# A change to a kernel

A Trainium2 kernel in raw Bass. Each change is traced through the code before it is run; then its result is given, and at the end why.

## The inputs

From the reference program:

~~~python
D_MODEL = 1024
BATCH = 1
SEQ = 256
DEPTH = 1
DEC_BATCH = 8
DEC_SEQ = 1
PAST_LEN = 256
PAGE_SIZE = 128
N_HEADS = 16
N_KV_HEADS = 8
HEAD_DIM = 64
ATT_WIDTH = N_HEADS * HEAD_DIM
KV_WIDTH = N_KV_HEADS * HEAD_DIM
Q_BLOCK = 128
FORGET_BIAS_INIT = 3.0
SSM_EXPAND = 2
D_INNER = SSM_EXPAND * D_MODEL
SSM_HEAD_DIM = 64
SSM_HEADS = D_INNER // SSM_HEAD_DIM
SSM_GROUPS = 4
D_STATE = 128
CONV_WIDTH = 4
CONV_DIM = D_INNER + 2 * SSM_GROUPS * D_STATE
SSD_CHUNK = 128
N_EXPERTS = 16
N_EXPERT_GROUPS = 4
EXPERTS_PER_GROUP = N_EXPERTS // N_EXPERT_GROUPS
TOP_K = 2
D_FF_EXPERT = D_MODEL // 2
IN_SIZES = (ATT_WIDTH, KV_WIDTH, KV_WIDTH, N_HEADS, D_INNER, CONV_DIM, SSM_HEADS, D_MODEL, D_MODEL)
IN_DIM = ATT_WIDTH + 2 * KV_WIDTH + N_HEADS + D_INNER + CONV_DIM + SSM_HEADS + 2 * D_MODEL
EPS = 1e-6
kernel_name = 'fox_ssd_gated_moe_adaln_decode_step'
~~~

The reference program's inputs, by name, type and shape:

~~~text
x_prompt: float32 [1, 256, 1024]
x_sample: float32 [8, 1, 1024]
cache_k: float32 [1, 20, 128, 8, 64]
cache_v: float32 [1, 20, 128, 8, 64]
cache_logf: float32 [1, 20, 128, 16]
state_ssm: float32 [1, 8, 32, 64, 128]
state_conv: float32 [1, 8, 3, 3072]
page_table: int32 [8, 2]
c_prompt: float32 [1, 1024]
c_sample: float32 [8, 1024]
w_mod: float32 [1, 1024, 6144]
b_mod: float32 [1, 6144]
g_norm1: float32 [1, 1024]
g_norm2: float32 [1, 1024]
w_in: float32 [1, 1024, 9264]
b_f: float32 [1, 16]
g_q: float32 [1, 64]
g_k: float32 [1, 64]
conv_w: float32 [1, 4, 3072]
conv_b: float32 [1, 3072]
dt_bias: float32 [1, 32]
a_log: float32 [1, 32]
d_skip: float32 [1, 32]
g_ssm: float32 [1, 2048]
w_pa: float32 [1, 1024, 1024]
w_pb: float32 [1, 2048, 1024]
w_o: float32 [1, 1024, 1024]
w_router: float32 [1024, 16]
b_router: float32 [16]
w_gate: float32 [1, 16, 1024, 512]
w_up: float32 [1, 16, 1024, 512]
w_down: float32 [1, 16, 512, 1024]
~~~

## The kernel

This version passes the check below. Parts that the changes do not touch are left out, as marked.

~~~python
import concourse.bass as bass
from concourse import mybir
from contextlib import ExitStack
F32 = mybir.dt.float32
BF16 = mybir.dt.bfloat16
I32 = mybir.dt.int32
ALU = mybir.AluOpType
ACT = mybir.ActivationFunctionType
AX = mybir.AxisListType
D = 1024
NP, NS = 256, 8
T = NP + NS
NC = NS + 1
KD = D // 128
NH, NKV, HD = 16, 8, 64
PAGE, NPG = 128, 2
KVW = NKV * HD
DI, SH, SG, NST = 2048, 32, 4, 128
CD = DI + 2 * SG * NST
NCB = CD // 128
NXB = DI // 128
HB = SH + NH
NE, EPG, NG, FF = 16, 4, 4, 512
EPS = 1e-6
COL_K, COL_V, COL_F = D, D + KVW, D + 2 * KVW
COL_Z = COL_F + NH
COL_X = COL_Z + DI
COL_DT = COL_X + CD
COL_G = COL_DT + SH
IN_DIM = COL_G + 2 * D
TOK = [(0, 128), (128, 128), (256, NS)]
SW = 256
SLOT = KD * SW
NSLOT = 6
NBANK = 7
BLK = 64
XW = 3 + NP + 4 * NS
XO = XW - 3
def build(nc, t):
    ctx = ExitStack()
    with ctx:
        def sb(name, shape, dt=F32):
            return ctx.enter_context(nc.sbuf_tensor(name, shape, dt))
        def sem(name):
            return ctx.enter_context(nc.semaphore(name))
        ring = sb("weight_ring", [128, NSLOT * SLOT])
        xT = sb("x_residual", [128, KD, T])
        hT = sb("h_normed", [128, KD, T])
        modT = sb("modulation", [128, 6 * KD, NC])
# ... lines 50 to 74 left out
        attT = sb("att_T", [128, KD, T])
# ... lines 76 to 94 left out
        zsS = sb("z_samples", [128, NXB, NS])
        ARENA = 14848
        ar = sb("arena", [128, ARENA])
        at = [0]
        def part(n):
            o = at[0]
            at[0] += n
            assert at[0] <= ARENA, at[0]
            return ar[:, o:o + n]
# ... lines 104 to 148 left out
        selT = ar[:, 12416:12416 + 2 * T].rearrange("p (e t) -> p e t", e=2)
# ... lines 150 to 153 left out
        xrow = hf[:, 0:D]
        xg = hf[:, D:2 * D].rearrange("p (k s) -> p k s", k=KD)
        outs = uf[:, 0:D]
# ... lines 157 to 159 left out
        def rows3(o, n=NE):
            return mr[:, o:o + 3 * n].rearrange("p (a e) -> p a e", a=3)
# ... lines 162 to 171 left out
        idx = sb("token_rows", [128, NE // 2], I32)
        asb = sb("assigned_bf", [128, 3, NE], BF16)
        rounds_sb = sb("rounds", [1, 1], I32)
        Y = attT
        yout = yq[:, 0:3 * D].rearrange("p (a d) -> p a d", a=3)
        banks = [ctx.enter_context(nc.psum_tensor(f"bank{i}", [128, 512], F32)) for i in range(8)]
        sbank = banks[7]
        jobs = [("cT",), ("vecs",)] + [("xt", a, f) for a in range(3) for f in range(2)]
        jobs += [("ssq", 0), ("mod", 1), ("modt", 1), ("cst", 0), ("cst", 1), ("mod", 0), ("modt", 0), ("fd",)]
# ... lines 181 to 221 left out
            if i == 5:
                jobs += [("hx", a, 0) for a in range(3)]
        jobs += [("lg", 7)] + [("hx", a, 1) for a in range(3)] + [("rk",)]
        late = [("yt", a, f) for f in range(2) for a in range(3)]
        NOBANK = {"ss", "ssm", "sc", "lg"}
        bank_of, at_bank = {}, [0] * NBANK
        for n, j in enumerate([j for j in jobs + late if j[0] not in NOBANK]):
            b = n % NBANK
            at_bank[b] += 1
            bank_of[j] = (b, at_bank[b])
        at_moe = [0] * NBANK
        for j in jobs:
            if j in bank_of:
                at_moe[bank_of[j][0]] += 1
        bank_filled = [sem(f"bank_filled{i}") for i in range(NBANK)]
        bank_read = [sem(f"bank_read{i}") for i in range(NBANK)]
        def slots_of(j):
            k = j[0]
            if k == "mod":
                return [("mod", 4 * j[1] + i) for i in range(4)]
            if k in ("q", "k", "v", "xbc", "z", "g"):
                base = {"q": 0, "k": COL_K, "v": COL_V, "xbc": COL_X, "z": COL_Z, "g": COL_G}[k]
                return [("in", base + SW * (j[1] // 2))]
            if k in ("pa", "o"):
                return [(k, j[1] // 2)]
            if k == "pb":
                return [(k, j[1] // 2, 0), (k, j[1] // 2, 1)]
            return []
# ... lines 250 to 257 left out
        slot_at, slot_count, arrived_at, held_by, before = {}, [0] * NSLOT, {}, {}, {}
# ... lines 259 to 280 left out
        def slot(s):
            r = slot_at[s]
            home = ring[:, r * SLOT:(r + 1) * SLOT] if r < NSLOT else \
                (attT[:].rearrange("p c t -> p (c t)")[:, 0:SLOT] if r == NSLOT else
                 u[:, 12:24, :].rearrange("p c t -> p (c t)")[:, 0:SLOT])
            return home.rearrange("p (k n) -> p k n", k=KD)
# ... lines 287 to 359 left out
        rk_ready = sem("ranks_ready")
        rk_shift = sem("ranks_shifted")
        sel_ready = sem("selection_ready")
        b7_filled = sem("gather_bank_filled")
        b7_read = sem("gather_bank_read")
        idx_ready = sem("token_rows_ready")
        xr_full = sem("token_rows_landed")
        selT_ready = sem("selection_T_ready")
        gate_done = sem("gate_product_done")
        up_done = sem("up_product_done")
        silu_ready = sem("gate_silu_ready")
        act_ready = sem("expert_act_ready")
        actT_done = sem("expert_act_transposed")
        actT_ready = sem("expert_act_T_copied")
        down_done = sem("down_product_done")
        out_ready = sem("expert_out_copied")
        comb_filled = sem("combined_bank_filled")
        comb_read = sem("combined_bank_read")
        yfin = sem("y_final_ready")
        y_zero = sem("expert_sum_zeroed")
        dve_step = sem("dve_step")
        act_step = sem("act_step")
        pool_step = sem("pool_step")
# ... lines 383 to 387 left out
        def stepper(eng, own):
            n = {}
            def link(ins, s=own):
                n[s.name] = n.get(s.name, 0) + 1
                ins.then_inc(s, 1)
                eng.wait_ge(s, n[s.name])
            return link
        def filled(eng, j):
            b, n = bank_of[j]
            eng.wait_ge(bank_filled[b], n)
            return banks[b]
        def release(eng, ins, j):
            b, n = bank_of[j]
            ins.then_inc(bank_read[b], 1)
            eng.wait_ge(bank_read[b], n)
        def read_out(eng, j):
            b, n = bank_of[j]
            eng.wait_ge(bank_read[b], n)
# ... lines 406 to 421 left out
        sh_d = t["sh_scratch"]
        NPAIR = NE // 2
        NMS = len(mslot)
        def load_no(j, kind, e):
            return 6 * j + 2 * kind + e
        def moe_uses(s):
            return len(range(s, 6 * NPAIR, NMS))
        fills = [("ids", 0), ("xf", 0, 0), ("xf", 0, 1), ("ids", 1)]
        for j in range(NPAIR):
            if j + 2 < NPAIR:
                fills += [("ids", j + 2)]
            if j + 1 < NPAIR:
                fills += [("xf", j + 1, 0), ("xf", j + 1, 1)]
        NFILL = len(fills)
        fill_no = {f: n for n, f in enumerate(fills)}
        block = ctx.enter_context(nc.Block())
        @block.sync
        def _(sp):
            def load_small():
                sp.dma_start(wfd[:, :, 0:SH], win[:, :, COL_DT:COL_DT + SH]).then_inc(late_in, 16)
                sp.dma_start(wfd[:, :, SH:HB], win[:, :, COL_F:COL_F + NH]).then_inc(late_in, 16)
                sp.dma_start(wr[:], t["w_router"].rearrange("(k p) e -> p k e", p=128)).then_inc(late_in, 16)
                for h in range(2):
                    sp.dma_start(gqk[64 * h:64 * h + 64, 0:1], t["g_q"].rearrange("o d -> d o")).then_inc(late_in, 16)
                    sp.dma_start(gqk[64 * h:64 * h + 64, 1:2], t["g_k"].rearrange("o d -> d o")).then_inc(late_in, 16)
                sp.dma_start(hcol[0:SH, 0:1], t["dt_bias"].rearrange("o d -> d o")).then_inc(late_in, 16)
                sp.dma_start(hcol[SH:HB, 0:1], t["b_f"].rearrange("o d -> d o")).then_inc(late_in, 16)
                sp.dma_start(hcol[0:SH, 1:2], t["a_log"].rearrange("o d -> d o")).then_inc(late_in, 16)
                sp.dma_start(hcol[0:SH, 2:3], t["d_skip"].rearrange("o d -> d o")).then_inc(late_in, 16)
                sp.dma_start(brow[:], t["b_router"].rearrange("(o d) -> o d", o=1)).then_inc(late_in, 16)
            stored = 0
            def store_states(n):
                nonlocal stored
                while stored < n:
                    sp.wait_ge(st_new, 2 * stored + 2)
                    sp.dma_start(so_d[stored], sst[stored % 2].rearrange("p (c n) -> p c n", c=NXB))\
                      .then_inc(st_out[stored % 2], 16)
                    stored += 1
            def load_expert(n, j):
                s, kind, e = n % NMS, n % 6 // 2, n % 2
                sp.dma_start(mslot[s], (wg, wu, wdn)[kind][2 * j + e]).then_inc(moe_full[s], 16)
            def freed(j, kind, r=0):
                sp.wait_ge((gate_done, up_done, down_done)[kind],
                           (r * NPAIR + (j + 1)) * 2 if kind == 2 else r * NPAIR + (j + 1))
            for s in loads:
                if s == ("in", COL_K):
                    load_small()
                if s == ("pb", 3, 0):
                    bk, use = bank_of[("yn",)]
                    sp.wait_ge(bank_filled[bk], use)
                    load_expert(0, 0)
                    store_states(NS)
                    for i in range(2):
                        sp.wait_ge(st_out[i], 16 * (NS // 2))
                    load_expert(1, 0)
                    load_expert(2, 0)
                if s == ("pb", 0, 0):
                    store_states(NS - 2)
                    for i in range(2):
                        sp.wait_ge(st_full[i], 16 * (NS // 2))
                if before[s]:
                    done_jobs = jobs[:jobs.index(last_user[before[s]])]
                    store_states(sum(j[0] == "ssm" for j in done_jobs))
                    b, use = bank_of[last_user[before[s]]]
# ... lines 486 to 503 left out
            def filled_by(job):
                bk, use = bank_of[job]
                sp.wait_ge(bank_filled[bk], use)
            filled_by(("pb", 7))
            load_expert(3, 0)
            for i in ring_order:
                filled_by(ring_last[i])
                n = 4 + ring_order.index(i)
                load_expert(n, n // 6)
            filled_by(("o", 7))
            load_expert(7, 1)
            for n in range(NMS, 6 * NPAIR):
                m = n - NMS
                freed(m // 6, m % 6 // 2)
                load_expert(n, n // 6)
            sp.wait_ge(rk_ready, 1)
            rounds = sp.value_load(rounds_sb[0:1, 0:1], min_val=1, max_val=5)
            with sp.If(rounds > 1):
                with sp.Fori(1, rounds) as r:
                    for n in range(6 * NPAIR):
                        m = (n - NMS) % (6 * NPAIR)
                        if n < NMS:
                            freed(m // 6, m % 6 // 2, r - 1)
                        else:
                            freed(m // 6, m % 6 // 2, r)
                        load_expert(n, n // 6)
            for j in late:
                a, f, (t0, n) = j[1], j[2], TOK[j[1]]
                read_out(sp, j)
                dst = t["y_prompt"].rearrange("o q d -> (o q) d")[t0:t0 + n] if a < 2 else \
                    t["y_sample"].rearrange("b o d -> (b o) d")
                sp.dma_start(dst[:, 512 * f:512 * f + 512], yout[0:n, a, 512 * f:512 * f + 512]).then_inc(o_y, 16)
# ... lines 536 to 541 left out
        def _(pool):
# ... lines 543 to 584 left out
            def page(i):
                return pool.value_load(pgs[0:1, bass.ds(i, 1)], min_val=0, max_val=ck.shape[0] - 1)
# ... lines 587 to 616 left out
            def load_state(b):
                if b >= 2:
                    pool.wait_ge(st_prod, b - 1)
                pool.dma_start(bc[b % 2], bc_d[b:b + 1, :].to_broadcast([128, 2 * SG * NST]))\
                    .then_inc(bc_full[b % 2], 16)
                if b >= 2:
                    pool.wait_ge(st_out[b % 2], 16 * (b // 2))
                pool.dma_start(sst[b % 2].rearrange("p (c n) -> p c n", c=NXB), st_d[b]).then_inc(st_full[b % 2], 16)
# ... lines 625 to 639 left out
                    load_state(b + 2)
            bk, use = bank_of[("pa", 7)]
            pool.wait_ge(bank_filled[bk], use)
            g.memset(Y[:], 0.0).then_inc(y_zero, 1)
            link(g.iota(tokrow, pattern=[[1, T]], base=0, channel_multiplier=0,
                        allow_small_or_imprecise_dtypes=True))
            pool.wait_ge(o_tail, 16 * 12)
            link(g.iota(tokw[:, :, 0:1], pattern=[[128, 3], [0, 1]], base=0, channel_multiplier=1,
                        allow_small_or_imprecise_dtypes=True), tokrow_ready)
            def high_rows(a):
                n = TOK[a][1]
                return h2tok[a][0:n].rearrange("t (k q) -> t q k", k=KD)
            for a, (t0, n) in enumerate(TOK):
                pool.wait_ge(raw_ready, a + 1)
# ... lines 654 to 661 left out
            pool.wait_ge(rk_ready, 1)
            rounds = pool.value_load(rounds_sb[0:1, 0:1], min_val=1, max_val=5)
            with pool.Fori(0, rounds) as r:
                for j in range(NPAIR):
                    pool.wait_ge(idx_ready, r * NPAIR + (j + 1))
                    if j:
                        pool.wait_ge(b7_filled, r * NFILL + (fill_no["xf", j - 1, 1] + 2))
                    else:
                        pool.wait_ge(b7_filled, r * NFILL + 1)
                    pool.sem_inc(rows_may_move, 1)
                    pool.indirect_dma_start(xrow, None, h2_d, bass.IndirectOffsetOnAxis(idx[:, j:j + 1], 0))\
                        .then_inc(xr_full, 16)
        @block.scalar
        def _(act):
            link = stepper(act, act_step)
            fn = nc.scalar.activation
            act.dma_start(crow[0:NS, :], t["c_sample"]).then_inc(cond_in, 16)
            act.dma_start(crow[NS:NC, :], t["c_prompt"]).then_inc(cond_in, 16)
            xp = t["x_prompt"].rearrange("o q d -> (o q) d")
            act.dma_start(xin[:, 0, :], xp[0:128, :]).then_inc(x_in, 16)
# ... lines 682 to 692 left out
            def shifted():
                act.wait_ge(h_samples, 1)
                for c in range(KD):
                    act.wait_ge(hs_ready, c + 1)
                    fn(hT[:, c, 0:NP], u[:, c, 0:NP], ACT.Identity, bias=modT[:, c, NS:NC]).then_inc(h_ready, 1)
            def conv_silu(i):
                act.wait_ge(conv_ready, i + 1)
                link(fn(u[:, i, 0:NP], cacc[:, i % 2, 0:NP], ACT.Silu))
                link(fn(u[:, i, NP:T], cacc[:, i % 2, NP + 3:XO:4], ACT.Silu), u_ready)
            for j in jobs:
# ... lines 703 to 742 left out
                elif k in ("kt", "vt"):
# ... lines 744 to 748 left out
                    dst = t[f"{kind}_prompt" if a < 2 else f"{kind}_sample"].rearrange("o b q h d -> (o b q) (h d)")
                    act.dma_start(dst[t0:t0 + n, :] if a < 2 else dst, o).then_inc(o_k if k == "kt" else o_small, 16)
                elif k == "s":
                    p = j[2]
# ... lines 753 to 835 left out
                elif k == "yn":
                    release(act, fn(sm2[:, 32:64], ps[:, 0:32], ACT.Sqrt, bias=epsc[:], scale=SG / DI), j)
                    act.wait_ge(sh_st, 16)
                    act.dma_start(shb[:, 0, :], sh_d[NS:NC, :].to_broadcast([128, D])).then_inc(shb_in, 16)
                    act.dma_start(shb[0:NS, 1, :], sh_d[0:NS, :]).then_inc(shb_in, 16)
                elif k == "shr":
# ... lines 842 to 846 left out
                elif k == "o":
# ... lines 848 to 850 left out
                    act.wait_ge(x_new, i + 1)
                    fn(hT[:, i, 0:NP], xT[:, i, 0:NP], ACT.Copy, scale=gsc[:, i, NS:NC]).then_inc(xgp_ready, 1)
                    act.wait_ge(xs_new, i + 1)
                    if i >= 4:
                        act.wait_ge(lg_done, i - 3)
                    fn(sqr[:, i % 4, :], xT[:, i, :], ACT.Square).then_inc(sq2_ready, 1)
                elif k == "hx" and j[2] == 0:
                    a, n = j[1], TOK[j[1]][1]
# ... lines 859 to 863 left out
                elif k == "lg" and j[1] == KD - 1:
                    act.wait_ge(lg_done, KD)
                    fn(rw[0][:, 0:2], sbank[:, 64:66], ACT.Sqrt, bias=epsc[:], scale=1.0 / D)
                    fn(rw[0][0:NS, 2:3], sbank[0:NS, 66:67], ACT.Sqrt, bias=epsc[0:NS], scale=1.0 / D).then_inc(sd_ready, 1)
                elif k == "rk":
                    act.wait_ge(d21_ready, 1)
                    fn(rw[5], rw[4], ACT.Exp).then_inc(rk_exp, 1)
                    for a, (t0, n) in enumerate(TOK):
                        act.wait_ge(h2_low, a + 1)
                        read_out(act, ("hx", a, 1))
                        act.dma_start(h2_d[t0:t0 + n, :], h2tok[a][0:n]).then_inc(h2_st, 16)
            def gathered(r, j, h):
                act.wait_ge(b7_filled, r * NFILL + (fill_no["xf", j, h] + 2))
                fn(xg[:, 4 * h:4 * h + 4, :], sbank[:].rearrange("p (k s) -> p k s", k=4), ACT.Copy).then_inc(b7_read, 1)
            def pair(r, j):
                it = r * NPAIR + j
                act.wait_ge(gate_done, it + 1)
                act.wait_ge(act_ready, it + 1)
                fn(gact, banks[0][:], ACT.Silu).then_inc(silu_ready, 1)
                if j + 1 < NPAIR:
                    gathered(r, j + 1, 0)
                act.wait_ge(actT_done, it + 1)
                fn(aT.rearrange("p k s -> p (k s)"), banks[4][:], ACT.Copy).then_inc(actT_ready, 1)
                if j + 1 < NPAIR:
                    gathered(r, j + 1, 1)
                for q in range(2):
                    act.wait_ge(down_done, it * 2 + (q + 1))
                    fn(outs[:, 512 * q:512 * q + 512], banks[2 + q][:], ACT.Copy).then_inc(out_ready, 1)
            act.wait_ge(rk_ready, 1)
            rounds = act.value_load(rounds_sb[0:1, 0:1], min_val=1, max_val=5)
            with act.Fori(0, rounds) as r:
                for h in range(2):
                    gathered(r, 0, h)
                for j in range(NPAIR):
                    pair(r, j)
            for j in late:
                ps, (a, f), n = filled(act, j), j[1:], TOK[j[1]][1]
                release(act, fn(yout[0:n, a, 512 * f:512 * f + 512], ps[0:n, :], ACT.Copy), j)
        @block.vector
        def _(dve):
            link = stepper(dve, dve_step)
            v = nc.vector
            for s in (act_ready, comb_read, rk_shift, b7_read):
                dve.sem_inc(s, 1)
            def square(c):
                v.tensor_tensor(u[:, c, :], xT[:, c, :], xT[:, c, :], ALU.mult).then_inc(sq_ready, 1)
            def gain(o, gv):
                return v.scalar_tensor_tensor(gsc[:], modT[:, o:o + KD, :], 1.0,
                                              vec[:, gv:gv + KD].unsqueeze(2).to_broadcast([128, KD, NC]),
                                              ALU.add, ALU.mult)
            def normed():
                link(gain(8, 48))
                for c in range(KD):
                    v.scalar_tensor_tensor(u[:, c, 0:NP], xT[:, c, 0:NP], gsc[:, c, NS:NC], rs[:, 0, 0:NP],
                                           ALU.mult, ALU.mult).then_inc(hs_ready, 1)
                hs = hT[:, :, NP:T]
                link(v.tensor_tensor(hs, xT[:, :, NP:T], gsc[:, :, 0:NS], ALU.mult))
                link(v.tensor_tensor(hs, hs, rs[:, 0:1, NP:T].to_broadcast([128, KD, NS]), ALU.mult))
            def weigh(a, b):
                dve.wait_ge(seg_exp, 8 * a + b + 1)
                w3 = wd[:, b % 3, :].rearrange("p (h k) -> p h k", h=4)
                link(v.tensor_tensor(w3, w3, cbm[:, b // 2:b // 2 + 1, :].to_broadcast([128, 4, 128]), ALU.mult), w_ready)
            def state_sum(b):
                dve.wait_ge(st_prod, b + 1)
                link(v.tensor_reduce(yT[:, :, NP + b], prod.rearrange("p (c n) -> p c n", c=NXB), AX.X, ALU.add), st_red)
            def first_max(src, m, best):
                link(v.tensor_reduce(m, src, AX.X, ALU.max))
                link(v.tensor_tensor(eq, src, m.unsqueeze(2).to_broadcast([128, 3, NE]), ALU.is_equal))
                link(v.tensor_tensor(eq, eq, w16[:].unsqueeze(1).to_broadcast([128, 3, NE]), ALU.mult))
                link(v.tensor_reduce(rw[3], eq, AX.X, ALU.max))
                link(v.tensor_tensor(best, eq, rw[3].unsqueeze(2).to_broadcast([128, 3, NE]), ALU.is_equal))
# ... lines 935 to 947 left out
            for j in jobs:
# ... lines 949 to 1191 left out
                elif k == "o":
# ... lines 1193 to 1196 left out
                    link(v.tensor_tensor(xT[:, i, NP:T], xT[:, i, NP:T], sm2[:, 16:24], ALU.add), xs_new)
                    v.tensor_tensor(hT[:, i, NP:T], xT[:, i, NP:T], gsc[:, i, 0:NS], ALU.mult).then_inc(xgs_ready, 1)
                elif k == "sw":
                    ps = filled(dve, j)
# ... lines 1201 to 1236 left out
            def select(r, j):
                for a, (t0, n) in enumerate(TOK):
                    ins = v.tensor_tensor(sel[0:n, a, :].rearrange("p (e s) -> p e s", e=2),
                                          iota[0:n].unsqueeze(1).to_broadcast([n, 2, BLK]),
                                          rk1[0:n, a, 2 * j:2 * j + 2].unsqueeze(2).to_broadcast([n, 2, BLK]),
                                          ALU.is_equal)
                ins.then_inc(sel_ready, 1)
            def tokens_of(r, j):
                dve.wait_ge(b7_filled, r * NFILL + (fill_no["ids", j] + 2))
                v.tensor_copy(idx[:, j:j + 1], sbank[:, 0:1]).then_inc(idx_ready, 1)
                v.tensor_copy(idf[:, j:j + 1], sbank[:, 0:1])
                v.tensor_copy(wsl[0:64, j:j + 1], sbank[0:64, 1 + 2 * j:2 + 2 * j])
                v.tensor_copy(wsl[64:128, j:j + 1], sbank[64:128, 2 + 2 * j:3 + 2 * j]).then_inc(b7_read, 1)
            def multiply(it):
                dve.wait_ge(silu_ready, it + 1)
                dve.wait_ge(up_done, it + 1)
                v.tensor_tensor(hact.rearrange("s (k p) -> s p k", k=4), gact.rearrange("s (p k) -> s p k", k=4),
                                banks[1][:].rearrange("s (p k) -> s p k", k=4), ALU.mult).then_inc(act_ready, 1)
            def combined(it):
                dve.wait_ge(comb_read, it * 8 + 1)
                for c in range(KD):
                    dve.wait_ge(comb_filled, it * 8 + (c + 1))
                    v.tensor_tensor(Y[:, c, :], Y[:, c, :], banks[5 + c % 2][:, 0:T], ALU.add).then_inc(comb_read, 1)
            rounds = dve.value_load(rounds_sb[0:1, 0:1], min_val=1, max_val=5)
            dve.wait_ge(y_zero, 1)
            dve.wait_ge(tokrow_ready, 1)
            with dve.Fori(0, rounds) as r:
                dve.wait_ge(rk_shift, r + 1)
                select(r, 0)
                tokens_of(r, 0)
                select(r, 1)
                tokens_of(r, 1)
                select(r, 2)
                for j in range(NPAIR):
                    it = r * NPAIR + j
                    multiply(it)
                    v.tensor_scalar(selT[:, j % 2, :], tokrow, idf[:, j:j + 1], wsl[:, j:j + 1],
                                    ALU.is_equal, ALU.mult).then_inc(selT_ready, 1)
                    if j:
                        combined(r * NPAIR + (j - 1))
                    if j + 2 < NPAIR:
                        tokens_of(r, j + 2)
                    if j + 3 < NPAIR:
                        select(r, j + 3)
                combined(r * NPAIR + (NPAIR - 1))
                dve.wait_ge(comb_read, r * 64 + 65)
                v.tensor_scalar(rk1, rk1, -float(BLK), None, ALU.add).then_inc(rk_shift, 1)
            link(v.tensor_tensor(Y[:, :, NP:T], Y[:, :, NP:T], modT[:, 40:48, 0:NS], ALU.mult))
            v.tensor_tensor(xT[:, :, NP:T], xT[:, :, NP:T], Y[:, :, NP:T], ALU.add).then_inc(yfin, 1)
            for c in range(KD):
                v.scalar_tensor_tensor(xT[:, c, 0:NP], Y[:, c, 0:NP], modT[:, 40 + c, NS:NC], xT[:, c, 0:NP],
                                       ALU.mult, ALU.add).then_inc(yfin, 1)
        @block.tensor
        def _(pe):
            mm, tr = nc.tensor.matmul, nc.tensor.transpose
            pe.sem_inc(b7_filled, 1)
            def start(j):
                b, n = bank_of[j]
                if n > 1:
                    pe.wait_ge(bank_read[b], n - 1)
                return banks[b]
            def done(ins, j):
                ins.then_inc(bank_filled[bank_of[j][0]], 1)
            def landed(s):
                pe.wait_ge(slot_full[slot_at[s]], arrived_at[s])
            def flip(out, x):
                k = x.shape[0]
                return tr(out, x, ident[0:k, 0:k])
            for j in jobs:
# ... lines 1306 to 1369 left out
                elif k in ("kn", "qn"):
                    pe.wait_ge(qk_sq, 1 if k == "kn" else 2 + j[1] // 4)
                    ins = mm(ps[:, 0:T], blk[:], u[:, j[1] % 4, :], start=True, stop=True)
                elif k == "kt":
# ... lines 1374 to 1577 left out
                elif k == "rk":
                    pe.wait_ge(asg_ready, 1)
                    for a in range(4):
                        for b in range(min(a + 1, 3)):
                            n = TOK[b][1]
                            ins = mm(ps[:, NE * a:NE * a + NE], (striu if a == b else onesb)[0:n, :], asb[0:n, b, :],
                                     start=b == 0, stop=b == min(a, 2))
                done(ins, j)
            for b in range(NBANK):
                pe.wait_ge(bank_read[b], at_moe[b])
            pe.wait_ge(rk_ready, 1)
            def ids(r, j):
                pe.wait_ge(sel_ready, r * NPAIR + (j + 1))
                pe.wait_ge(b7_read, r * NFILL + (fill_no["ids", j] + 1))
                for a, (t0, n) in enumerate(TOK):
                    ins = mm(sbank[:, 0:1 + NE], sel[0:n, a, :], tokw[0:n, a, :], start=a == 0, stop=a == 2)
                ins.then_inc(b7_filled, 1)
            def turn(r, j, h):
                if h == 0:
                    pe.wait_ge(xr_full, (r * NPAIR + (j + 1)) * 16)
                pe.wait_ge(b7_read, r * NFILL + (fill_no["xf", j, h] + 1))
                for q in range(4):
                    c = 4 * h + q
                    ins = flip(sbank[:, 128 * q:128 * q + 128], xrow[:, 128 * c:128 * c + 128])
                ins.then_inc(b7_filled, 1)
            def weights(r, j, kind, e):
                n = load_no(j, kind, e)
                s, use = n % NMS, n // NMS + 1
                pe.wait_ge(moe_full[s], (r * moe_uses(s) + use) * 16)
                return mslot[s].rearrange("p (k n) -> p k n", k=(KD, KD, 4)[kind])
            def gate_up(r, j):
                pe.wait_ge(b7_read, r * NFILL + (fill_no["xf", j, 1] + 2))
                for i, sig in enumerate((gate_done, up_done)):
                    ws = [weights(r, j, i, e) for e in range(2)]
                    for c in range(KD):
                        for e in range(2):
                            ins = mm(banks[i][BLK * e:BLK * e + BLK, :], xg[:, c, BLK * e:BLK * e + BLK],
                                     ws[e][:, c, :], start=c == 0, stop=c == KD - 1, tile_position=(0, BLK * e))
                    ins.then_inc(sig, 1)
            def turn_act(it):
                pe.wait_ge(act_ready, it + 2)
                for q in range(4):
                    ins = flip(banks[4][:, 128 * q:128 * q + 128], hact[:, 128 * q:128 * q + 128])
                ins.then_inc(actT_done, 1)
            def down(r, j):
                it = r * NPAIR + j
                pe.wait_ge(actT_ready, it + 1)
                ws = [weights(r, j, 2, e) for e in range(2)]
                for q in range(2):
                    for c in range(4):
                        for e in range(2):
                            ins = mm(banks[2 + q][BLK * e:BLK * e + BLK, :], aT[:, c, BLK * e:BLK * e + BLK],
                                     ws[e][:, c, 512 * q:512 * q + 512], start=c == 0,
                                     stop=c == 3, tile_position=(0, BLK * e))
                    ins.then_inc(down_done, 1)
            def combine(r, j):
                it = r * NPAIR + j
                pe.wait_ge(selT_ready, it + 1)
                for c in range(KD):
                    if c % 4 == 0:
                        pe.wait_ge(out_ready, it * 2 + (c // 4 + 1))
                    pe.wait_ge(comb_read, it * 8 + max(c, 1))
                    mm(banks[5 + c % 2][:, 0:T], outs[:, 128 * c:128 * c + 128], selT[:, j % 2, :], start=True, stop=True)\
                        .then_inc(comb_filled, 1)
            pe.wait_ge(tokrow_ready, 1)
            pe.wait_ge(tokw_ready, 1)
            rounds = pe.value_load(rounds_sb[0:1, 0:1], min_val=1, max_val=5)
            with pe.Fori(0, rounds) as r:
                ids(r, 0)
                turn(r, 0, 0)
                turn(r, 0, 1)
                ids(r, 1)
                for j in range(NPAIR):
                    gate_up(r, j)
                    if j:
                        combine(r, j - 1)
                    if j + 2 < NPAIR:
                        ids(r, j + 2)
                    if j + 1 < NPAIR:
                        turn(r, j + 1, 0)
                    turn_act(r * NPAIR + j)
                    if j + 1 < NPAIR:
                        turn(r, j + 1, 1)
                    down(r, j)
                combine(r, NPAIR - 1)
            for j in late:
                a, f, (t0, n) = j[1], j[2], TOK[j[1]]
                pe.wait_ge(yfin, 4 * f + 5)
                ps = start(j)
                for q in range(4):
                    ins = flip(ps[0:n, 128 * q:128 * q + 128], xT[:, 4 * f + q, t0:t0 + n])
                done(ins, j)
OUTS = [("y_prompt", (1, NP, D)), ("y_sample", (NS, 1, D)), ("k_prompt", (1, 1, NP, NKV, HD)),
# ... lines 1671 to 1673 left out
def kernel(**inputs):
# ... lines 1675 to 1679 left out
    for name, x in inputs.items():
        a = np.ascontiguousarray(x)
        arrays["in_" + name] = a
        t[name] = nc.dram_tensor("in_" + name, a.shape, mybir.dt.from_np(a.dtype), kind="ExternalInput").ap()
    for name, shape in OUTS:
        t[name] = nc.dram_tensor("out_" + name, shape, F32, kind="ExternalOutput").ap()
    t["h2_scratch"] = nc.dram_tensor("h2_scratch", (T, D), F32, kind="Internal").ap()
    t["sh_scratch"] = nc.dram_tensor("sh_scratch", (NC, D), F32, kind="Internal").ap()
    t["bc_scratch"] = nc.dram_tensor("bc_scratch", (NS, 2 * SG * NST), F32, kind="Internal").ap()
# ... lines 1689 to 1692 left out
~~~

## The check

Each version is built for the chip and then run in the instruction-level simulator with its race detector on. The run must end, and the outputs must be finite and agree with the reference within bounds. A version can fail by a data race, a semaphore race, a deadlock, NaN or inf, wrong values, a read of memory that it has not written, or a refusal by the build. The simulator fills memory that was never written with NaN and refuses most reads of bytes that still belong to an earlier tile.

## Change 1, to the kernel above

~~~diff
--- before.py
+++ after.py
@@ -172,7 +172,8 @@
         idx = sb("token_rows", [128, NE // 2], I32)
         asb = sb("assigned_bf", [128, 3, NE], BF16)
         rounds_sb = sb("rounds", [1, 1], I32)
-        Y = attT
+        ysb = zsS[:].rearrange("p c b -> p (c b)")[:, 0:KD * NS].rearrange("p (c b) -> p c b", c=KD)
+        ygs = zsS[:].rearrange("p c b -> p (c b)")[:, KD * NS:2 * KD * NS].rearrange("p (c b) -> p c b", c=KD)
         yout = yq[:, 0:3 * D].rearrange("p (a d) -> p a d", a=3)
         banks = [ctx.enter_context(nc.psum_tensor(f"bank{i}", [128, 512], F32)) for i in range(8)]
         sbank = banks[7]
@@ -222,7 +223,7 @@
             if i == 5:
                 jobs += [("hx", a, 0) for a in range(3)]
         jobs += [("lg", 7)] + [("hx", a, 1) for a in range(3)] + [("rk",)]
-        late = [("yt", a, f) for f in range(2) for a in range(3)]
+        late = [("yt", a, f) for f in range(2) for a in range(2)] + [("yt", 2, f) for f in range(2)]
         NOBANK = {"ss", "ssm", "sc", "lg"}
         bank_of, at_bank = {}, [0] * NBANK
         for n, j in enumerate([j for j in jobs + late if j[0] not in NOBANK]):
@@ -360,8 +361,8 @@
         rk_ready = sem("ranks_ready")
         rk_shift = sem("ranks_shifted")
         sel_ready = sem("selection_ready")
-        b7_filled = sem("gather_bank_filled")
-        b7_read = sem("gather_bank_read")
+        b7_filled = sem("token_id_bank_filled")
+        b7_read = sem("token_id_bank_read")
         idx_ready = sem("token_rows_ready")
         xr_full = sem("token_rows_landed")
         selT_ready = sem("selection_T_ready")
@@ -375,8 +376,11 @@
         out_ready = sem("expert_out_copied")
         comb_filled = sem("combined_bank_filled")
         comb_read = sem("combined_bank_read")
-        yfin = sem("y_final_ready")
-        y_zero = sem("expert_sum_zeroed")
+        xf_filled = sem("token_row_banks_filled")
+        xf_read = sem("token_row_banks_read")
+        samp_gated = sem("combined_samples_gated")
+        samp_read = sem("combined_samples_read")
+        samp_added = sem("combined_samples_added")
         dve_step = sem("dve_step")
         act_step = sem("act_step")
         pool_step = sem("pool_step")
@@ -422,18 +426,16 @@
         sh_d = t["sh_scratch"]
         NPAIR = NE // 2
         NMS = len(mslot)
+        turns = []
+        for j in range(NPAIR):
+            turns += [(j, 0), (j, 1)] + ([(j - 1, 2)] if j else [])
+        turns += [(NPAIR - 1, 2)]
         def load_no(j, kind, e):
-            return 6 * j + 2 * kind + e
+            return 2 * turns.index((j, kind)) + e
         def moe_uses(s):
             return len(range(s, 6 * NPAIR, NMS))
-        fills = [("ids", 0), ("xf", 0, 0), ("xf", 0, 1), ("ids", 1)]
-        for j in range(NPAIR):
-            if j + 2 < NPAIR:
-                fills += [("ids", j + 2)]
-            if j + 1 < NPAIR:
-                fills += [("xf", j + 1, 0), ("xf", j + 1, 1)]
-        NFILL = len(fills)
-        fill_no = {f: n for n, f in enumerate(fills)}
+        def comb_bank(c):
+            return banks[(0, 1, 5, 6)[c % 4]]
         block = ctx.enter_context(nc.Block())
         @block.sync
         def _(sp):
@@ -457,10 +459,11 @@
                     sp.dma_start(so_d[stored], sst[stored % 2].rearrange("p (c n) -> p c n", c=NXB))\
                       .then_inc(st_out[stored % 2], 16)
                     stored += 1
-            def load_expert(n, j):
-                s, kind, e = n % NMS, n % 6 // 2, n % 2
+            def load_expert(n):
+                (j, kind), e, s = turns[n // 2], n % 2, n % NMS
                 sp.dma_start(mslot[s], (wg, wu, wdn)[kind][2 * j + e]).then_inc(moe_full[s], 16)
-            def freed(j, kind, r=0):
+            def freed(n, r=0):
+                j, kind = turns[n // 2]
                 sp.wait_ge((gate_done, up_done, down_done)[kind],
                            (r * NPAIR + (j + 1)) * 2 if kind == 2 else r * NPAIR + (j + 1))
             for s in loads:
@@ -469,12 +472,12 @@
                 if s == ("pb", 3, 0):
                     bk, use = bank_of[("yn",)]
                     sp.wait_ge(bank_filled[bk], use)
-                    load_expert(0, 0)
+                    load_expert(0)
                     store_states(NS)
                     for i in range(2):
                         sp.wait_ge(st_out[i], 16 * (NS // 2))
-                    load_expert(1, 0)
-                    load_expert(2, 0)
+                    load_expert(1)
+                    load_expert(2)
                 if s == ("pb", 0, 0):
                     store_states(NS - 2)
                     for i in range(2):
@@ -505,28 +508,26 @@
                 bk, use = bank_of[job]
                 sp.wait_ge(bank_filled[bk], use)
             filled_by(("pb", 7))
-            load_expert(3, 0)
+            load_expert(3)
             for i in ring_order:
                 filled_by(ring_last[i])
                 n = 4 + ring_order.index(i)
-                load_expert(n, n // 6)
+                load_expert(n)
             filled_by(("o", 7))
-            load_expert(7, 1)
+            load_expert(7)
             for n in range(NMS, 6 * NPAIR):
-                m = n - NMS
-                freed(m // 6, m % 6 // 2)
-                load_expert(n, n // 6)
+                freed(n - NMS)
+                load_expert(n)
             sp.wait_ge(rk_ready, 1)
             rounds = sp.value_load(rounds_sb[0:1, 0:1], min_val=1, max_val=5)
             with sp.If(rounds > 1):
                 with sp.Fori(1, rounds) as r:
                     for n in range(6 * NPAIR):
-                        m = (n - NMS) % (6 * NPAIR)
                         if n < NMS:
-                            freed(m // 6, m % 6 // 2, r - 1)
+                            freed(6 * NPAIR + n - NMS, r - 1)
                         else:
-                            freed(m // 6, m % 6 // 2, r)
-                        load_expert(n, n // 6)
+                            freed(n - NMS, r)
+                        load_expert(n)
             for j in late:
                 a, f, (t0, n) = j[1], j[2], TOK[j[1]]
                 read_out(sp, j)
@@ -640,7 +641,6 @@
                     load_state(b + 2)
             bk, use = bank_of[("pa", 7)]
             pool.wait_ge(bank_filled[bk], use)
-            g.memset(Y[:], 0.0).then_inc(y_zero, 1)
             link(g.iota(tokrow, pattern=[[1, T]], base=0, channel_multiplier=0,
                         allow_small_or_imprecise_dtypes=True))
             pool.wait_ge(o_tail, 16 * 12)
@@ -664,10 +664,7 @@
             with pool.Fori(0, rounds) as r:
                 for j in range(NPAIR):
                     pool.wait_ge(idx_ready, r * NPAIR + (j + 1))
-                    if j:
-                        pool.wait_ge(b7_filled, r * NFILL + (fill_no["xf", j - 1, 1] + 2))
-                    else:
-                        pool.wait_ge(b7_filled, r * NFILL + 1)
+                    pool.wait_ge(xf_filled, (r * NPAIR + j) * 2 + 1)
                     pool.sem_inc(rows_may_move, 1)
                     pool.indirect_dma_start(xrow, None, h2_d, bass.IndirectOffsetOnAxis(idx[:, j:j + 1], 0))\
                         .then_inc(xr_full, 16)
@@ -872,30 +869,46 @@
                         act.wait_ge(h2_low, a + 1)
                         read_out(act, ("hx", a, 1))
                         act.dma_start(h2_d[t0:t0 + n, :], h2tok[a][0:n]).then_inc(h2_st, 16)
-            def gathered(r, j, h):
-                act.wait_ge(b7_filled, r * NFILL + (fill_no["xf", j, h] + 2))
-                fn(xg[:, 4 * h:4 * h + 4, :], sbank[:].rearrange("p (k s) -> p k s", k=4), ACT.Copy).then_inc(b7_read, 1)
+            def gathered(it, h):
+                act.wait_ge(xf_filled, it * 2 + (h + 2))
+                fn(xg[:, 4 * h:4 * h + 4, :], banks[5 + h][:].rearrange("p (k s) -> p k s", k=4), ACT.Copy)\
+                    .then_inc(xf_read, 1)
+            def put_out(it):
+                for q in range(2):
+                    act.wait_ge(down_done, it * 2 + (q + 1))
+                    act.wait_ge(comb_filled, it * 8 + 1)
+                    fn(outs[:, 512 * q:512 * q + 512], banks[2 + q][:], ACT.Copy).then_inc(out_ready, 1)
+            def samples_of(it):
+                act.wait_ge(samp_added, it + 1)
+                for c in range(KD):
+                    act.wait_ge(comb_filled, it * 8 + (c + 2))
+                    fn(ysb[:, c, :], comb_bank(c)[:, NP:T], ACT.Copy).then_inc(samp_read, 1)
             def pair(r, j):
                 it = r * NPAIR + j
                 act.wait_ge(gate_done, it + 1)
                 act.wait_ge(act_ready, it + 1)
                 fn(gact, banks[0][:], ACT.Silu).then_inc(silu_ready, 1)
                 if j + 1 < NPAIR:
-                    gathered(r, j + 1, 0)
+                    for h in range(2):
+                        gathered(it + 1, h)
+                if j:
+                    put_out(r * NPAIR + (j - 1))
                 act.wait_ge(actT_done, it + 1)
                 fn(aT.rearrange("p k s -> p (k s)"), banks[4][:], ACT.Copy).then_inc(actT_ready, 1)
-                if j + 1 < NPAIR:
-                    gathered(r, j + 1, 1)
-                for q in range(2):
-                    act.wait_ge(down_done, it * 2 + (q + 1))
-                    fn(outs[:, 512 * q:512 * q + 512], banks[2 + q][:], ACT.Copy).then_inc(out_ready, 1)
+                if j:
+                    samples_of(r * NPAIR + (j - 1))
+            act.sem_inc(xf_read, 2)
+            act.sem_inc(out_ready, 1)
+            act.sem_inc(samp_read, 1)
             act.wait_ge(rk_ready, 1)
             rounds = act.value_load(rounds_sb[0:1, 0:1], min_val=1, max_val=5)
             with act.Fori(0, rounds) as r:
                 for h in range(2):
-                    gathered(r, 0, h)
+                    gathered(r * NPAIR, h)
                 for j in range(NPAIR):
                     pair(r, j)
+                put_out(r * NPAIR + (NPAIR - 1))
+                samples_of(r * NPAIR + (NPAIR - 1))
             for j in late:
                 ps, (a, f), n = filled(act, j), j[1:], TOK[j[1]][1]
                 release(act, fn(yout[0:n, a, 512 * f:512 * f + 512], ps[0:n, :], ACT.Copy), j)
@@ -903,7 +916,7 @@
         def _(dve):
             link = stepper(dve, dve_step)
             v = nc.vector
-            for s in (act_ready, comb_read, rk_shift, b7_read):
+            for s in (act_ready, comb_read, rk_shift, b7_read, samp_added):
                 dve.sem_inc(s, 1)
             def square(c):
                 v.tensor_tensor(u[:, c, :], xT[:, c, :], xT[:, c, :], ALU.mult).then_inc(sq_ready, 1)
@@ -1242,7 +1255,7 @@
                                           ALU.is_equal)
                 ins.then_inc(sel_ready, 1)
             def tokens_of(r, j):
-                dve.wait_ge(b7_filled, r * NFILL + (fill_no["ids", j] + 2))
+                dve.wait_ge(b7_filled, r * NPAIR + (j + 2))
                 v.tensor_copy(idx[:, j:j + 1], sbank[:, 0:1]).then_inc(idx_ready, 1)
                 v.tensor_copy(idf[:, j:j + 1], sbank[:, 0:1])
                 v.tensor_copy(wsl[0:64, j:j + 1], sbank[0:64, 1 + 2 * j:2 + 2 * j])
@@ -1253,12 +1266,15 @@
                 v.tensor_tensor(hact.rearrange("s (k p) -> s p k", k=4), gact.rearrange("s (p k) -> s p k", k=4),
                                 banks[1][:].rearrange("s (p k) -> s p k", k=4), ALU.mult).then_inc(act_ready, 1)
             def combined(it):
-                dve.wait_ge(comb_read, it * 8 + 1)
                 for c in range(KD):
-                    dve.wait_ge(comb_filled, it * 8 + (c + 1))
-                    v.tensor_tensor(Y[:, c, :], Y[:, c, :], banks[5 + c % 2][:, 0:T], ALU.add).then_inc(comb_read, 1)
+                    dve.wait_ge(comb_filled, it * 8 + (c + 2))
+                    v.scalar_tensor_tensor(xT[:, c, 0:NP], comb_bank(c)[:, 0:NP], modT[:, 40 + c, NS:NC], xT[:, c, 0:NP],
+                                           ALU.mult, ALU.add).then_inc(comb_read, 1)
+                dve.wait_ge(samp_read, it * 8 + 9)
+                v.tensor_tensor(ygs, ysb, modT[:, 40:48, 0:NS], ALU.mult).then_inc(samp_gated, 1)
+                dve.wait_ge(samp_gated, it + 1)
+                v.tensor_tensor(xT[:, :, NP:T], xT[:, :, NP:T], ygs, ALU.add).then_inc(samp_added, 1)
             rounds = dve.value_load(rounds_sb[0:1, 0:1], min_val=1, max_val=5)
-            dve.wait_ge(y_zero, 1)
             dve.wait_ge(tokrow_ready, 1)
             with dve.Fori(0, rounds) as r:
                 dve.wait_ge(rk_shift, r + 1)
@@ -1268,28 +1284,23 @@
                 tokens_of(r, 1)
                 select(r, 2)
                 for j in range(NPAIR):
-                    it = r * NPAIR + j
-                    multiply(it)
+                    multiply(r * NPAIR + j)
                     v.tensor_scalar(selT[:, j % 2, :], tokrow, idf[:, j:j + 1], wsl[:, j:j + 1],
                                     ALU.is_equal, ALU.mult).then_inc(selT_ready, 1)
-                    if j:
-                        combined(r * NPAIR + (j - 1))
                     if j + 2 < NPAIR:
                         tokens_of(r, j + 2)
                     if j + 3 < NPAIR:
                         select(r, j + 3)
+                    if j:
+                        combined(r * NPAIR + (j - 1))
                 combined(r * NPAIR + (NPAIR - 1))
-                dve.wait_ge(comb_read, r * 64 + 65)
                 v.tensor_scalar(rk1, rk1, -float(BLK), None, ALU.add).then_inc(rk_shift, 1)
-            link(v.tensor_tensor(Y[:, :, NP:T], Y[:, :, NP:T], modT[:, 40:48, 0:NS], ALU.mult))
-            v.tensor_tensor(xT[:, :, NP:T], xT[:, :, NP:T], Y[:, :, NP:T], ALU.add).then_inc(yfin, 1)
-            for c in range(KD):
-                v.scalar_tensor_tensor(xT[:, c, 0:NP], Y[:, c, 0:NP], modT[:, 40 + c, NS:NC], xT[:, c, 0:NP],
-                                       ALU.mult, ALU.add).then_inc(yfin, 1)
         @block.tensor
         def _(pe):
             mm, tr = nc.tensor.matmul, nc.tensor.transpose
             pe.sem_inc(b7_filled, 1)
+            pe.sem_inc(xf_filled, 1)
+            pe.sem_inc(comb_filled, 1)
             def start(j):
                 b, n = bank_of[j]
                 if n > 1:
@@ -1588,27 +1599,35 @@
             pe.wait_ge(rk_ready, 1)
             def ids(r, j):
                 pe.wait_ge(sel_ready, r * NPAIR + (j + 1))
-                pe.wait_ge(b7_read, r * NFILL + (fill_no["ids", j] + 1))
+                pe.wait_ge(b7_read, r * NPAIR + (j + 1))
                 for a, (t0, n) in enumerate(TOK):
                     ins = mm(sbank[:, 0:1 + NE], sel[0:n, a, :], tokw[0:n, a, :], start=a == 0, stop=a == 2)
                 ins.then_inc(b7_filled, 1)
-            def turn(r, j, h):
+            def turn(it, h):
                 if h == 0:
-                    pe.wait_ge(xr_full, (r * NPAIR + (j + 1)) * 16)
-                pe.wait_ge(b7_read, r * NFILL + (fill_no["xf", j, h] + 1))
+                    pe.wait_ge(xr_full, (it + 1) * 16)
+                pe.wait_ge(xf_read, it * 2 + (h + 1))
                 for q in range(4):
                     c = 4 * h + q
-                    ins = flip(sbank[:, 128 * q:128 * q + 128], xrow[:, 128 * c:128 * c + 128])
-                ins.then_inc(b7_filled, 1)
+                    ins = flip(banks[5 + h][:, 128 * q:128 * q + 128], xrow[:, 128 * c:128 * c + 128])
+                ins.then_inc(xf_filled, 1)
             def weights(r, j, kind, e):
                 n = load_no(j, kind, e)
                 s, use = n % NMS, n // NMS + 1
                 pe.wait_ge(moe_full[s], (r * moe_uses(s) + use) * 16)
                 return mslot[s].rearrange("p (k n) -> p k n", k=(KD, KD, 4)[kind])
             def gate_up(r, j):
-                pe.wait_ge(b7_read, r * NFILL + (fill_no["xf", j, 1] + 2))
+                it = r * NPAIR + j
+                pe.wait_ge(xf_read, it * 2 + 4)
                 for i, sig in enumerate((gate_done, up_done)):
                     ws = [weights(r, j, i, e) for e in range(2)]
+                    last = (it - 2) * 8 + (6 + i) if j > 1 else None
+                    if last is not None:
+                        pe.wait_ge(comb_read, last)
+                        pe.wait_ge(samp_read, last)
+                    elif j == 0:
+                        pe.wait_ge(comb_read, it * 8 + 1)
+                        pe.wait_ge(samp_read, it * 8 + 1)
                     for c in range(KD):
                         for e in range(2):
                             ins = mm(banks[i][BLK * e:BLK * e + BLK, :], xg[:, c, BLK * e:BLK * e + BLK],
@@ -1622,6 +1641,7 @@
             def down(r, j):
                 it = r * NPAIR + j
                 pe.wait_ge(actT_ready, it + 1)
+                pe.wait_ge(out_ready, it * 2 + 1)
                 ws = [weights(r, j, 2, e) for e in range(2)]
                 for q in range(2):
                     for c in range(4):
@@ -1633,36 +1653,44 @@
             def combine(r, j):
                 it = r * NPAIR + j
                 pe.wait_ge(selT_ready, it + 1)
+                if j + 2 < NPAIR:
+                    pe.wait_ge(xf_read, it * 2 + 8)
                 for c in range(KD):
                     if c % 4 == 0:
-                        pe.wait_ge(out_ready, it * 2 + (c // 4 + 1))
-                    pe.wait_ge(comb_read, it * 8 + max(c, 1))
-                    mm(banks[5 + c % 2][:, 0:T], outs[:, 128 * c:128 * c + 128], selT[:, j % 2, :], start=True, stop=True)\
+                        pe.wait_ge(out_ready, it * 2 + (c // 4 + 2))
+                    if c >= 4:
+                        pe.wait_ge(comb_read, it * 8 + (c - 2))
+                        pe.wait_ge(samp_read, it * 8 + (c - 2))
+                    mm(comb_bank(c)[:, 0:T], outs[:, 128 * c:128 * c + 128], selT[:, j % 2, :], start=True, stop=True)\
                         .then_inc(comb_filled, 1)
             pe.wait_ge(tokrow_ready, 1)
             pe.wait_ge(tokw_ready, 1)
             rounds = pe.value_load(rounds_sb[0:1, 0:1], min_val=1, max_val=5)
             with pe.Fori(0, rounds) as r:
+                it0 = r * NPAIR
                 ids(r, 0)
-                turn(r, 0, 0)
-                turn(r, 0, 1)
+                turn(it0, 0)
+                turn(it0, 1)
                 ids(r, 1)
                 for j in range(NPAIR):
                     gate_up(r, j)
+                    if j + 1 < NPAIR:
+                        turn(it0 + (j + 1), 0)
+                        turn(it0 + (j + 1), 1)
+                    if j + 2 < NPAIR:
+                        ids(r, j + 2)
+                    if j:
+                        down(r, j - 1)
+                    turn_act(it0 + j)
                     if j:
                         combine(r, j - 1)
-                    if j + 2 < NPAIR:
-                        ids(r, j + 2)
-                    if j + 1 < NPAIR:
-                        turn(r, j + 1, 0)
-                    turn_act(r * NPAIR + j)
-                    if j + 1 < NPAIR:
-                        turn(r, j + 1, 1)
-                    down(r, j)
+                down(r, NPAIR - 1)
                 combine(r, NPAIR - 1)
             for j in late:
                 a, f, (t0, n) = j[1], j[2], TOK[j[1]]
-                pe.wait_ge(yfin, 4 * f + 5)
+                pe.wait_ge(comb_read, rounds * (8 * NPAIR) + (4 * f - 3))
+                if a == 2:
+                    pe.wait_ge(samp_added, rounds * NPAIR + 1)
                 ps = start(j)
                 for q in range(4):
                     ins = flip(ps[0:n, 128 * q:128 * q + 128], xT[:, 4 * f + q, t0:t0 + n])
~~~

### Trace

1. The diff, in order.
 - `Y = attT` goes; `ysb` and `ygs` become two 64-column halves of `zsS`.
 - `late` is reordered so that the sample tiles come last.
 - `b7_*` now cover only ids. New semaphores: `xf_filled`, `xf_read`, `samp_gated`, `samp_read`, `samp_added`. `yfin` and `y_zero` go.
 - `turns` gives a new expert load order; `fills` goes; `comb_bank` is banks 0, 1, 5, 6.
 - SP: `load_expert` and `freed` are indexed by `turns`.
 - Pool: no memset; the gather waits on `xf_filled`.
 - ACT: `gathered` reads banks 5 and 6; `put_out` is delayed by one pair; `samples_of` is new; three initial increments.
 - DVE: `combined` adds into `xT` directly and runs later in the iteration; the tail goes.
 - PE: `turn` writes banks 5+h; new waits; `down` and `combine` are delayed; the late waits change.

2. Sizes. `zsS` is [128, 16, 8], so 128 columns, and `KD * NS` = 64. The slices 0:64 and 64:128 fit. `ysb` is written by ACT before DVE reads it (`samp_read >= it*8 + 9`), and `ygs` is written before its read through `samp_gated`. All reads of them are preceded by writes.

3. Load order. `turns` has 1 + 1 per pair plus downs: (0,0),(0,1),(1,0),(1,1),(0,2),(2,0)..., 24 entries and 48 loads. PE uses gate/up(1) before down(0), which matches. `freed(n)` takes the same index, and `6*NPAIR + n - NMS` lies in range for n < NMS. The load numbers and PE's `weights` share `turns`. This closes.

4. Could the start deadlock? Initial values: `xf_filled` 1, `xf_read` 2, `comb_filled` 1, `out_ready` 1, `samp_read` 1, `comb_read` 1, `samp_added` 1.
 - `turn(0,0)` waits `xf_read` 1 and `turn(0,1)` waits 2; both pass. `gathered(0,0)` waits `xf_filled` 2, `gathered(0,1)` 3; `xf_read` becomes 4, and `gate_up(r=0, j=0)` waits 4.
 - `turn(1,0)` waits 3, `turn(1,1)` waits 4. Pool's gather for pair 1 waits `xf_filled >= 3`, that is, both turns of pair 0 done. Fine.
 - In trip j=1: `down(0)` needs `actT_ready` 1 and `out_ready` 1; `turn_act(1)` needs `act_ready` 3, given by `multiply(1)`; ACT's `put_out(0)` needs `down_done` 1, 2 and `comb_filled` 1. PE issues `down(0)` before `turn_act(1)`, so ACT's later wait on `actT_done` 2 is met. No cycle.

5. `combine(0)`: `xf_read >= 8` means `gathered(2, both)` is done (2 + 6), so banks 5 and 6 are free of token rows of pair 2. Chunk c=4 waits `comb_read` and `samp_read` >= 2, i.e. chunk 0 read by both; c=7 waits 5, chunk 3. Within one combine the reuse is guarded against both readers.

6. `outs`, `aT`, `hact`, `selT`. `put_out(it)` waits `comb_filled >= 8it + 1`, all combines of earlier pairs. The `aT` copy of pair j follows `put_out(j-1)`, which waited `down_done`. `multiply(j)` waits `up_done`, later in PE order than `turn_act(j-1)`, and the Trainium skill's TensorE page states that matmuls complete in program order. `selT[j%2]` is rewritten after `combined(j-2)`, which waited for that combine's fills. All hold.

7. Banks 0 and 1 across pairs. Before `gate_up(2)`, `last` = 0*8 + 6 = 6 for bank 0 and 7 for bank 1. `comb_read` after chunk c of `it` is 8it + c + 2, so 6 and 7 mean chunks 4 and 5 read. Those are exactly the last uses of banks 0 and 1. For j=0 the wait 8it+1 covers all chunks of the previous round. Closed.

8. Banks 5 and 6 across pairs. `comb_bank(6)` is bank 5 and `comb_bank(7)` is bank 6. `combine(0)` ends trip j=1. Trip j=2 runs `gate_up(2)`, then `turn(3,0)` writing bank 5 and `turn(3,1)` writing bank 6. Is there a wait for the readers of chunks 6 and 7 of pair 0, which would need `comb_read` and `samp_read` at 8 and 9?
 - `gate_up(2)` waits at most 7 on both: chunk 5.
 - `turn(3,0)` waits `xf_read >= 7`: initial 2 plus five copies, the fifth being `gathered(2,0)`. `gate_up(2)` already waited for 8. ACT issues these copies in `pair(0, 1)` before `samples_of(0)`, so they say nothing about the sample reads.
 - `turn(3,0)` waits `xr_full >= 64`: the gather of pair 3. Pool issues it after `idx_ready` 4 and `xf_filled` 7. DVE gives `idx_ready` 4 in `tokens_of(r, 3)` in trip 1, ahead of `combined(0)` in the same trip. `xf_filled` comes from PE.
 - `weights` waits on expert loads, which SP gates by PE's own semaphores.
 So DVE's `scalar_tensor_tensor` reading `comb_bank(6)[:, 0:NP]` and ACT's copy of `comb_bank(6)[:, NP:T]` are unordered with the transposes filling all 512 columns of bank 5. Likewise chunk 7 and bank 6. The earlier kernel had kept token rows in bank 7, away from the combine banks. The same gap stands for j=3 to 6.

9. Round end: a next round calls `turn(it0,...)` before its trip j=0 and `gate_up(r,0)`; DVE's `rk_shift` follows `combined` of the last pair and orders `ids(r,0)`, and that DVE program also waited `samp_read`. Covered.

10. The late tiles. `(yt, 0, 0)` and `(yt, 1, 0)` wait `comb_read >= 64R - 3`, chunk 3 of the last pair; the f=1 pair waits 64R + 1, all DVE reads, but nothing on `samp_read`. `start(j)` waits only the job-phase `bank_read`. The starting bank depends on job lines left out, but the first four late tiles take four consecutive banks mod 7, and only 2, 3, 4 are outside the combine set. At least one therefore falls on bank 0, 1, 5 or 6, where ACT's reads of chunks 4 to 7 are not ordered before it. A second unordered pair exists whatever the start.

11. Semaphore arithmetic elsewhere is monotone with one incrementing engine each: `xf_read`, `out_ready`, `samp_read` by ACT; `comb_filled`, `xf_filled` by PE; `samp_added` by DVE. No semaphore race shows.

12. Ranking: step 8 is met first, in round 0 at trip j=2, and its missing ordering does not depend on timing; step 10 comes at the end. The PSUM page adds that two engines on one bank and quadrant collide, with wrong data. The forecast is a race report on bank 5 between the token-row transpose and the reads of combined chunk 6.

Verdict before the run: it fails with a data race (chance of passing: 5 in 100).

### Result

The version failed with a data race.

~~~text
PsumBankConflict: PSUM bank conflict (core 0): Activation READ(bank0) and the earlier DVE READ(bank0) both use PSUM bank 0, partitions 0-31, and nothing orders them: the earlier instruction is DVE instruction #829 and engine Activation is only synchronized with DVE instructions through #820.
Prior Instruction I-4908 : DVE TensorScalarPtr wait:S[combined_bank_filled]>=R[DVE_tmp_4905] out=[dt.float32@x_residual_set:[[2112, 128], [1, 256]]] in=[dt.float32@bank0_set:[[512, 128], [1, 256]], dt.float32@modulation_set+368:[[432, 128], [1, 1]], dt.float32@x_residual_set:[[2112, 128], [1, 256]]] op0=AluOpType.mult reverse0=False op1=AluOpType.add reverse1=False apply_transpose=False is_tensor_scalar_addr=False is_scalar_tensor_tensor=True is_tensor_tensor_scan=False negate_second_output=False  update:S[combined_bank_read]++1
Current Instruction I-2732 : ACT Activation wait:S[combined_bank_filled]>=R[Activation_tmp_2729] out=[dt.float32@z_samples_set:[[128, 128], [1, 8]]] in=[dt.float32@bank0_set+256:[[512, 128], [1, 8]], 0, 1, 0] func=ActivationFunctionType.Copy  update:S[combined_samples_read]++1
~~~

## Trying a fix

The message names two reads of bank 0, partitions 0-31: DVE instruction #829, the prompt half of combined chunk 0, and the Activation copy of its sample columns at offset 256. Both wait only for `combined_bank_filled`; Activation knows DVE only through #820. The change's new `samples_of` sets this off, since reads by two engines on one bank and quadrant also collide and disjoint columns do not help. After DVE's read of chunk c, `comb_read` stands at `8*it + c + 2`, so ACT should wait for that count; letting DVE wait for ACT would delay the larger sum. Two bank reuses need mending too: `turn` for pair 3 and later overwrites chunks 6 and 7 in banks 5 and 6, and late tiles reuse combine banks without waiting for both readers.

~~~diff
--- before.py
+++ after.py
@@ -882,5 +882,5 @@
                 act.wait_ge(samp_added, it + 1)
                 for c in range(KD):
-                    act.wait_ge(comb_filled, it * 8 + (c + 2))
+                    act.wait_ge(comb_read, it * 8 + (c + 2))
                     fn(ysb[:, c, :], comb_bank(c)[:, NP:T], ACT.Copy).then_inc(samp_read, 1)
             def pair(r, j):
@@ -1676,6 +1676,8 @@
                     gate_up(r, j)
                     if j + 1 < NPAIR:
-                        turn(it0 + (j + 1), 0)
-                        turn(it0 + (j + 1), 1)
+                        for h in range(2):
+                            if j > 1:
+                                pe.wait_ge(samp_read, (it0 + (j - 2)) * 8 + (8 + h))
+                            turn(it0 + (j + 1), h)
                     if j + 2 < NPAIR:
                         ids(r, j + 2)
@@ -1690,4 +1692,7 @@
                 a, f, (t0, n) = j[1], j[2], TOK[j[1]]
                 pe.wait_ge(comb_read, rounds * (8 * NPAIR) + (4 * f - 3))
+                for c in range(4, KD):
+                    if comb_bank(c) is banks[bank_of[j][0]]:
+                        pe.wait_ge(samp_read, rounds * (8 * NPAIR) + (c - 6))
                 if a == 2:
                     pe.wait_ge(samp_added, rounds * NPAIR + 1)
~~~

Each sample copy now follows DVE's read of its chunk, so `samp_read` also stands for DVE's read, and the new waits before `turn` and the late tiles cover both readers. No cycle appears: DVE asks for sample copies only after all eight chunks, and the new PE wait concerns a pair combined one trip earlier. The remaining risks are the late counts and an unseen conflict in left-out lines, such as earlier users of `zsS`; they are moderate. Chance of passing: 83 in 100.

The patched version ran through, but was refused by a rule of the check.

~~~text
negative_wait: it waits on a semaphore against a negative constant, or a register that may be negative, for which a chip waits for ever: leave such a wait out: ['PE_tmp_9068', 'PE_tmp_9099', 'PE_tmp_9113']
~~~

### A second try, on top of the first

The first patch's ordering held: the run went through and the conflict is gone. A rule about wait targets, which the conflict had hidden, now refuses three PE registers. Their expressions are not printed, but their close numbers likely point at the late tiles. There, change 1 writes `rounds * (8 * NPAIR) + (4 * f - 3)`, so f=0 adds -3 for two tiles; the first patch's `c - 6` likely adds the third, through -2 or -1. With `rounds` from 1 to 5 the sums are at least 61, so it is likely that the rule does not use that minimum. The repair needs a target without a negative addend: `samp_read` at `rounds * (8 * NPAIR) + 1` counts every sample copy, each of which followed DVE's read, and so covers both data and banks.

~~~diff
--- before.py
+++ after.py
@@ -1691,8 +1691,5 @@
             for j in late:
                 a, f, (t0, n) = j[1], j[2], TOK[j[1]]
-                pe.wait_ge(comb_read, rounds * (8 * NPAIR) + (4 * f - 3))
-                for c in range(4, KD):
-                    if comb_bank(c) is banks[bank_of[j][0]]:
-                        pe.wait_ge(samp_read, rounds * (8 * NPAIR) + (c - 6))
+                pe.wait_ge(samp_read, rounds * (8 * NPAIR) + 1)
                 if a == 2:
                     pe.wait_ge(samp_added, rounds * NPAIR + 1)
~~~

The target is one initial increment plus 64 copies per round, exactly ACT's final count, so the wait ends and holds no negative addend. The last copy follows DVE's read of chunk 7, which orders every prompt sum before the transposes; `samp_added` still covers the sample sums. The remaining risk is that the three registers belong to other waits in the loop, though those have nonnegative values and occur more than three times. Chance of passing: 88 in 100.

The patched version passed the check.

The run confirms that the read conflict and the refusal of negative targets are gone; the patched version was not run on a chip. The patch cures the fault. The waits before `turn` and the late tiles were not tested alone. That the three registers belonged to late tiles is now borne out, but the second try counted wrongly: the addend -3 stands at three tiles, the sample tile with f=0 included. Six consecutive late banks out of seven also take in bank 0 or bank 1, so `c - 6` gave at least one more negative addend. Which of these targets the three registers held is not printed. All these sums are positive at run time, so the second patch satisfies a rule of the check and removes no wait that would have hung a chip. Both f=0 prompt tiles now wait for every read, more than a tile outside the combine banks needs.

## Why change 1 failed

The Trainium skill's PSUM page gives the rule: ScalarE and VectorE reads in one bank and quadrant, disjoint columns included, raise `PSUM_COLLISION` when they overlap, and mostly return wrong data. In the earlier kernel DVE alone read the combined banks. The refusal has its own rule: a wait target must not be one that the check takes as possibly negative. Here it refused three registers of the late waits, very likely for negative addends to a multiple of `rounds`, although the real sums are positive.

The trace in hindsight. The outcome was reached by a wrong cause. Step 8 decided it, on a PE write into bank 5. Step 5 considered both readers only against PE's reuse, never against each other.

Step 12 is false: "step 8 is met first, in round 0 at trip j=2". The chunk 0 reads of pair 0 come after `combine(r, 0)` at the end of trip j=1.

The gap of step 8 holds on recount: chunk 6 of pair 0 needs `samp_read` 8, and `turn(3,0)` lacked it; no run showed it alone. The patched version waits for (0 + (2 - 2)) * 8 + 8 = 8 in round 0. Step 10's gap at the late tiles is closed by `samp_read` at 64R + 1 for every tile. Step 10 accepted the target 64R - 3, which is positive at run time but likely one of those the check refused.

Step 7's "Closed." is too wide. No `gate_up` stands between `combine(r, 6)` and `combine(r, 7)`, and chunks 0 and 1 of the latter wait for no `comb_read`, so in the failing version they could overwrite banks 0 and 1 before DVE had read chunks 4 and 5 of pair 6. In the patched version `put_out` of pair 7 follows `samples_of` of pair 6 on ACT, which now waits for those DVE reads.

To carry over. When a change gives a PSUM bank a second reading engine, check that the two readers are ordered with each other, as well as against the next writer; reads of disjoint columns in one bank and quadrant still collide.
